# A change to a kernel

A Trainium2 kernel in Tile. Each change is traced through the code before it is run; then its result is given, and at the end why.

## The inputs

From the reference program:

~~~python
D_MODEL = 1024
BATCH = 1
SEQ = 512
DEPTH = 2
N_A = DEPTH // 2
N_B = DEPTH - N_A
PLE_DIM = 256
N_HEADS = 16
HEAD_DIM = 64
ROPE_DIM = 32
QK_DIM = HEAD_DIM + ROPE_DIM
Q_LORA = 384
KV_LORA = 256
MIX_WIDTH = N_HEADS * HEAD_DIM
MLA_IN = Q_LORA + KV_LORA + ROPE_DIM + MIX_WIDTH
SB_IN = 2 * MIX_WIDTH
ROPE_THETA = 10000.0
Q_BLOCK = 128
EPS = 1e-6
kernel_name = "yoco_mla_stickbreaking_hybrid"
_drawn_inputs = setup_inputs
def setup_inputs(seed: int = 0) -> dict:
    key = jax.random.key(seed)
    ks = jax.random.split(key, 24)
    def w(k, shape, fan_in):
        return jax.random.normal(k, shape, jnp.float32) * (fan_in ** -0.5)
    def gain(k, shape):
        return 1.0 + 0.02 * jax.random.normal(k, shape, jnp.float32)
    x = jax.random.normal(ks[0], (BATCH, SEQ, D_MODEL), jnp.float32)
    p = jax.random.normal(ks[1], (DEPTH, BATCH, SEQ, PLE_DIM), jnp.float32)
    offs = jax.random.randint(ks[2], (BATCH, 1), 0, 1024, dtype=jnp.int32)
    positions = offs + jnp.arange(SEQ, dtype=jnp.int32)[None, :]
    return {
        "x": x,
        "p": p,
        "positions": positions,
        "mla_ln_g": gain(ks[3], (N_A, D_MODEL)),
        "mla_w_in": w(ks[4], (N_A, D_MODEL, MLA_IN), D_MODEL),
        "mla_q_norm_g": gain(ks[5], (N_A, Q_LORA)),
        "mla_kv_norm_g": gain(ks[6], (N_A, KV_LORA)),
        "mla_w_q_up": w(ks[7], (N_A, Q_LORA, N_HEADS * QK_DIM), Q_LORA),
        "mla_w_kv_up": w(ks[8], (N_A, KV_LORA, N_HEADS * 2 * HEAD_DIM), KV_LORA),
        "mla_q_head_g": gain(ks[9], (N_A, QK_DIM)),
        "mla_k_head_g": gain(ks[10], (N_A, QK_DIM)),
        "mla_w_out": w(ks[11], (N_A, MIX_WIDTH, D_MODEL), MIX_WIDTH),
        "kv_ln_g": gain(ks[12], (D_MODEL,)),
        "w_kv_shared": w(ks[13], (D_MODEL, 2 * MIX_WIDTH), D_MODEL),
        "sb_ln_g": gain(ks[14], (N_B, D_MODEL)),
        "sb_w_in": w(ks[15], (N_B, D_MODEL, SB_IN), D_MODEL),
        "sb_w_out": w(ks[16], (N_B, MIX_WIDTH, D_MODEL), MIX_WIDTH),
        "ple_w_proj": w(ks[17], (DEPTH, PLE_DIM, D_MODEL), PLE_DIM),
        "ple_w_gate": w(ks[18], (DEPTH, D_MODEL, D_MODEL), D_MODEL),
    }
def setup_inputs(seed=0):
    import zlib
    import numpy as np
    out = dict(_drawn_inputs(seed))
    spreads = {}
    factors = {'mla_ln_g': 8.0,
     'mla_q_norm_g': 8.0,
     'mla_kv_norm_g': 8.0,
     'mla_q_head_g': 8.0,
     'mla_k_head_g': 8.0,
     'kv_ln_g': 8.0,
     'sb_ln_g': 8.0}
    for name, (base, spread) in spreads.items():
        noise = np.random.default_rng([zlib.crc32(name.encode()), seed]).standard_normal(out[name].shape)
        drawn = base * np.exp(spread * noise) if base else spread * noise
        out[name] = __import__('jax').numpy.asarray(drawn.astype(out[name].dtype))
    for name, factor in factors.items():
        out[name] = (out[name] * factor).astype(out[name].dtype)
    return out
~~~

## The kernel

This version passes the check below. Parts that the changes do not touch are left out, as marked.

~~~python
from contextlib import contextmanager
import concourse.bass as bass
from concourse import mybir
from concourse.masks import make_identity
F32 = mybir.dt.float32
F32R = mybir.dt.float32r
BF16 = mybir.dt.bfloat16
I32 = mybir.dt.int32
AF = mybir.ActivationFunctionType
ALU = mybir.AluOpType
AX = mybir.AxisListType
PSUM = bass.MemoryType.PSUM
DRAM = bass.MemoryType.DRAM
P = 128
S = 512
D = 1024
NK = D // P
NT = S // P
NH = 16
HD = 64
RD = 32
QK = HD + RD
QL = 384
KL = 256
GH = 4
NG = NH // GH
EPS = 1e-6
NEG = -1.0e30
NCOL = 29
C_LN, C_QN, C_KVN, C_KVLN, C_SBLN = 0, 8, 11, 13, 21
INV_FREQ = [1.0, 0.5623413324356079, 0.3162277638912201, 0.17782793939113617, 0.10000000149011612,
# ... lines 32 to 34 left out
PTC = 11 * P
WARM = 10
MLA_LEAD = (4, 4, 2)
MLA_PRIO = (50, 50, 50, 50)
MLA_FILL = (0, 100)
SB_PREP = 60
GATES = (4, 1, 1, 2, 0)
HALVES = (0, 0, 2, 6)
EMBEDS = (0, 8, 9)
SPREAD = "gst"
SPREAD_PLE = "gstt"
def _two_pi_parts():
    import math
    rest = 2.0 * math.pi
    parts = []
    for _ in range(2):
        e = math.floor(math.log2(abs(rest)))
        q = 2.0 ** (e - 11)
        c = round(rest / q) * q
        parts.append(c)
        rest -= c
    parts.append(rest)
    return parts
def f32(ap):
    return ap.bitcast(F32)
def trunk_kernel(tc, A):
    from contextlib import ExitStack
    with ExitStack() as ctx:
        Trunk(ctx, tc, A).run()
class Trunk:
    def __init__(self, ctx, tc, A):
        self.tc, self.nc, self.A = tc, tc.nc, A
        self.cp = ctx.enter_context(tc.tile_pool(name="cp", bufs=1))
        self.sp = ctx.enter_context(tc.tile_pool(name="sp", bufs=1))
        self.pp = ctx.enter_context(tc.tile_pool(name="pp", bufs=1, space=PSUM))
        self.dp = ctx.enter_context(tc.tile_pool(name="dp", bufs=1, space=DRAM))
        self.n = 0
        self.lin = False
        self.last_pe = None
    BUFS = {"A": 8, "B": 10, "qk": 8, "hat": 6, "gate": 8, "v": 2, "f": 6, "e": 12, "ws": 3, "wh": 2, "wl": 2, "R": 1,
            "sm": 16, "smg": 3, "g": 2, "s": 2, "t": 3, "o": 1}
    def t(self, shape, dt, tag):
        self.n += 1
        return self.sp.tile(shape, dt, tag=tag, name=f"{tag}{self.n}", bufs=self.BUFS[tag])
    def ps(self, shape, tag):
        self.n += 1
        return self.pp.tile(shape, F32, tag=tag, name=f"{tag}{self.n}", bufs=self.BUFS[tag])
    @contextmanager
    def pri(self, d):
        self.tc.cur_priority += d
        yield
        self.tc.cur_priority -= d
    def gps(self, shape):
        tag = self.cyc[0]
        self.cyc = self.cyc[1:] + tag
        return self.ps(shape, tag)
    def const(self, shape, dt, name):
        return self.cp.tile(shape, dt, tag=name, name=name)
    def pe(self, ins):
        if self.lin:
            if self.last_pe is not None:
                self.tc.add_manual_dep(ins.ins, self.last_pe.name,
                                       mybir.DependencyInfo(mybir.DependencyClass.NoSync, mybir.DependencyReason.DATA),
                                       reason="order")
            self.last_pe = ins.ins
        return ins
    def mm(self, *a, **kw):
        return self.pe(self.nc.tensor.matmul(*a, **kw))
    def tr(self, *a):
        return self.pe(self.nc.tensor.transpose(*a))
    def mm3(self, ps, wh, wl, xh, xl, first, last):
        mm = self.mm
        mm(ps, lhsT=wh, rhs=xh, start=first, stop=False)
        mm(ps, lhsT=wh, rhs=xl, start=False, stop=False)
        mm(ps, lhsT=wl, rhs=xh, start=False, stop=last)
    def split_w(self, src, shape, lo_engine=None):
        nc = self.nc
        lo_engine = lo_engine or self.lo_engine
        wh = self.t(shape, F32R, "wh")
        wl = self.t(shape, F32R, "wl")
        nc.scalar.copy(out=wh, in_=src)
        lo_engine.tensor_tensor(out=wl, in0=src, in1=f32(wh), op=ALU.subtract)
        return wh, wl
    def load_w(self, src, shape):
        ws = self.t(shape, F32, "ws")
        self.nc.sync.dma_start(out=ws, in_=src)
        return ws
    def split_act(self, src, tag, scale=None, lo_engine=None):
        nc = self.nc
        if tag == "A":
# ... lines 125 to 134 left out
        return hi, lo
    def gemm(self, w_dram, acts, evac, first=None):
        for m in range(w_dram.shape[0]):
            self.gemm_chunk(w_dram[m], m, acts, evac, k0=first(m) if first else 0)
    def gemm_chunk(self, *args, **kw):
        for _ in self.gemm_gen(*args, **kw):
            pass
    def gemm_gen(self, w_dram, m, acts, evac, gain=None, k0=0, k1=NK, parts=1, fine=False):
        nc = self.nc
        nk = k1 - k0
        with self.pri(-self.wp):
            ws = self.load_w(w_dram[:, k0:k1], [P, nk, P])
            lo_engine = None
            if gain is not None:
                nc.gpsimd.tensor_tensor(out=ws, in0=ws, in1=gain.unsqueeze(2).to_broadcast((P, nk, P)), op=ALU.mult)
                lo_engine = self.sb_lo
            wh, wl = self.split_w(ws, [P, nk, P], lo_engine)
        w = S // parts
        for i in range(parts):
            cs = slice(i * w, (i + 1) * w)
            ps = self.gps([P, w])
            for k in range(nk):
                xh, xl = acts[k0 + k]
                with self.pri(self.mp):
                    self.mm3(ps, wh[:, k], wl[:, k], xh[:, cs], xl[:, cs], k == 0, k == nk - 1)
                if (fine or k == NK // 2 - 1) and k < nk - 1:
                    yield
            with self.pri(-self.wp):
                evac(m, ps, cs) if parts > 1 else evac(m, ps)
    def row_of(self, col):
        nc = self.nc
        ps = self.ps([P, S], "o")
        for t in range(NT):
            nc.tensor.transpose(ps[:, t * P:(t + 1) * P], col[:, t:t + 1].to_broadcast((P, P)), self.ident)
        r = self.t([P, S], F32, "R")
        nc.scalar.copy(out=r, in_=ps)
        return r
    def setup(self):
        nc, A = self.nc, self.A
        self.maskb = self.const([P, S], BF16, "maskb")
        nc.vector.memset(self.maskb, 0.0)
        idle = self.maskb[:, 0:S - P]
        wps = self.ps([P, S - P], "t")
        nc.scalar.activation(self.const([P, 1], F32, "tbl"), idle[:, 0:1], AF.Square)
        for _ in range(WARM):
            nc.tensor.matmul(wps, lhsT=idle[:, 0:P], rhs=idle, start=True, stop=True)
        self.ident = self.const([P, P], F32, "ident")
        make_identity(nc, self.ident)
        self.ones = self.const([P, P], F32, "ones")
        nc.vector.memset(self.ones, 1.0)
        self.mhalf = self.const([P, 1], F32, "mhalf")
        nc.vector.memset(self.mhalf, -0.5)
        self.mask = self.const([P, S], BF16, "mask")
        nc.gpsimd.memset(self.mask, 0.0)
        nc.gpsimd.affine_select(out=self.mask[:, S - P:S], in_=self.mask[:, S - P:S], pattern=[[-1, P]],
                                compare_op=ALU.is_ge, fill=NEG, base=0, channel_multiplier=1)
        nc.gpsimd.affine_select(out=self.maskb[:, S - P:S], in_=self.maskb[:, S - P:S], pattern=[[-1, P]],
                                compare_op=ALU.not_equal, fill=1.0, base=0, channel_multiplier=1)
        self.maskp = self.const([P, 3 * P], BF16, "maskp")
        nc.vector.memset(self.maskp, 0.0)
        for c in (1, 2):
            d = self.maskp[:, c * P:(c + 1) * P]
            nc.gpsimd.affine_select(out=d, in_=d, pattern=[[-1, P]], compare_op=ALU.not_equal, fill=1.0, base=0,
                                    channel_multiplier=1)
        self.pt = []
        for i in range(2):
            pair = []
            for nm in "hl":
                t = self.const([P, PTC], F32R, f"pt{nm}{i}")
                nc.vector.memset(f32(t[:, 9 * P:10 * P]), 0.0)
                pair.append(t)
            self.pt.append(pair)
    def load_small(self):
        nc, A = self.nc, self.A
        self.hg = self.const([QK, 2], F32, "hg")
        nc.sync.dma_start(out=self.hg, in_=A["head_cols"])
        self.grow = self.const([P, 2 * RD], F32, "grow")
        nc.sync.dma_start(out=self.grow, in_=A["rope_gains"].to_broadcast((P, 2 * RD)))
        self.pos = self.const([P, NT], I32, "pos")
        nc.sync.dma_start(out=self.pos, in_=A["positions"])
    def rope_tables(self):
        nc = self.nc
        v = nc.vector
        H = RD // 2
# ... lines 219 to 256 left out
    def rope(self, out, x, ct, st):
        nc = self.nc
        H = RD // 2
        t1 = self.t(list(x.shape), F32, "f")
        if len(x.shape) == 4:
            ct, st = [a.unsqueeze(2).to_broadcast(x.shape) for a in (ct, st)]
        lo, hi = [(slice(None),) * (len(x.shape) - 1) + (q,) for q in (slice(0, H), slice(H, RD))]
        nc.gpsimd.tensor_tensor(out=t1[lo], in0=x[hi], in1=st[lo], op=ALU.mult)
        nc.gpsimd.tensor_tensor(out=t1[hi], in0=x[lo], in1=st[hi], op=ALU.mult)
        nc.gpsimd.tensor_tensor(out=out, in0=x, in1=ct, op=ALU.mult)
        nc.gpsimd.tensor_tensor(out=out, in0=out, in1=t1, op=ALU.add)
    def mla_in(self):
        nc, A = self.nc, self.A
        gc = self.const([P, NCOL], F32, "gc")
        self.gc = gc
        MC = (QL + KL) // P
        tags = "ggssttt"
        acc = [self.ps([P, S], x) for x in tags[:MC]]
        xacts = []
        sqx = self.t([P, S], F32, "f")
        xss = []
        def square(k):
            if k == 0:
                nc.scalar.activation(sqx, xss[k], AF.Square)
            else:
                sq = self.t([P, S], F32, "f")
                nc.scalar.activation(sq, xss[k], AF.Square)
                nc.gpsimd.tensor_tensor(out=sqx, in0=sqx, in1=sq, op=ALU.add)
# ... lines 285 to 311 left out
        self.xacts = xacts
# ... lines 313 to 323 left out
                nc.scalar.activation(s2, acc[m], AF.Square)
                nc.gpsimd.tensor_tensor(out=sqs[-1], in0=sqs[-1], in1=s2, op=ALU.add)
        self.cq, self.ckv = lats[:QL // P], lats[QL // P:]
        sps = self.ps([P, 3, NT], "o")
        for i, sq in enumerate([sqx] + sqs):
            for t in range(NT):
                nc.tensor.matmul(sps[:, i, t:t + 1], lhsT=sq[:, t * P:(t + 1) * P], rhs=self.ones[:, 0:1],
# ... lines 331 to 335 left out
        vx, vq, vkv, exx, euq, t0, skv2, krc = [w[:, i] for i in range(8)]
# ... lines 337 to 340 left out
        v.tensor_scalar(out=euq, in0=vq, scalar1=EPS, scalar2=None, op0=ALU.mult)
        self.euq = euq
        sx = self.const([P, 2, NT], F32, "sxkv")
        nc.gpsimd.tensor_tensor(out=sx[:, 0], in0=vx, in1=self.mhalf.to_broadcast((P, NT)), op=ALU.pow)
        nc.gpsimd.tensor_tensor(out=sx[:, 1], in0=vkv, in1=self.mhalf.to_broadcast((P, NT)), op=ALU.pow)
        self.sx, self.skv = sx[:, 0], sx[:, 1]
        v.scalar_tensor_tensor(out=skv2, in0=self.skv, scalar=1.0 / QK, in1=self.skv, op0=ALU.mult, op1=ALU.mult)
        self.skv2 = skv2
        self.R1 = self.row_of(self.sx)
# ... lines 350 to 355 left out
    def k_rope(self):
        nc, v = self.nc, self.nc.vector
        t0, krc = self.krw
        ws = self.load_w(self.A["w_r"], [P, NK, RD])
        wr = self.t([P, NK, 2 * RD], F32R, "wh")
        nc.scalar.copy(out=wr[:, :, 0:RD], in_=ws)
        v.tensor_tensor(out=wr[:, :, RD:2 * RD], in0=ws, in1=f32(wr[:, :, 0:RD]), op=ALU.subtract)
        kt = self.ps([2 * RD, S], "t")
        for k in range(NK):
            for i, x in enumerate(self.xacts[k]):
                nc.tensor.matmul(kt, lhsT=wr[:, k], rhs=x, start=(k == 0 and i == 0), stop=(k == NK - 1 and i == 1))
        krt = self.t([2 * RD, S], F32, "f")
        nc.scalar.copy(out=krt, in_=kt)
        kps = self.ps([P, NT, 2 * RD], "t")
        for t in range(NT):
            nc.tensor.transpose(kps[:, t], krt[:, t * P:(t + 1) * P], self.ident[0:2 * RD, 0:2 * RD])
        kr = self.const([P, NT, RD], F32, "kr")
        nc.scalar.copy(out=kr, in_=kps[:, :, RD:2 * RD])
        v.tensor_tensor(out=kr, in0=kps[:, :, 0:RD], in1=kr, op=ALU.add)
        ksq = self.t([P, NT, RD], F32, "f")
        v.tensor_tensor(out=ksq, in0=kr, in1=kr, op=ALU.mult)
        v.tensor_reduce(t0, ksq, axis=AX.X, op=ALU.add)
        v.tensor_tensor(out=krc, in0=self.sx, in1=self.sx, op=ALU.mult)
        v.scalar_tensor_tensor(out=krc, in0=krc, scalar=1.0 / QK, in1=t0, op0=ALU.mult, op1=ALU.mult)
        v.tensor_scalar(out=krc, in0=krc, scalar1=EPS, scalar2=None, op0=ALU.add)
        self.krc = krc
        self.rope_tables()
        self.krot = self.const([P, NT, RD], F32, "krot")
        self.rope(self.krot, kr, *self.tabs[1])
    def gate_raw(self, R, tag):
        def evac(m, ps):
            g = self.t([P, S], F32, tag)
            self.nc.vector.tensor_tensor(out=g, in0=ps, in1=R, op=ALU.mult)
            self.gates[m] = g
        return evac
    def silu(self, m):
        nc = self.nc
        sg = self.t([P, S], F32, "f")
        nc.scalar.activation(sg, self.gates[m], AF.Sigmoid)
        nc.gpsimd.tensor_tensor(out=self.gates[m], in0=self.gates[m], in1=sg, op=ALU.mult)
    def gated(self, m):
        o = self.outs[m]
        e = self.nc.gpsimd if m < NK - 1 else self.nc.vector
        e.tensor_tensor(out=o, in0=o, in1=self.gates[m], op=ALU.mult)
        self.og[m] = self.split_act(o, "A")
    def mla_group(self, g, res):
        nc, A, v = self.nc, self.A, self.nc.vector
# ... lines 403 to 406 left out
        sm = self.t([P, 8, NT * GH], F32, "smg")
        ssq, uq, rq, ssk, uk, rk, fa, fb = [sm[:, i] for i in range(8)]
        for t in range(NT):
            ts = slice(t * P, (t + 1) * P)
            ps = self.gps([P, GH * QK])
            for k in range(3):
                ch, cl = self.cq[k]
                with self.pri(self.mp):
                    self.mm3(ps, ch[:, ts], cl[:, ts], wqh[:, k], wql[:, k], k == 0, k == 2)
            sq = self.t([P, GH, QK], F32, "f")
            nc.scalar.activation(sq, ps, AF.Square)
            for i in range(2):
# ... lines 419 to 422 left out
        b4 = lambda a: a.unsqueeze(2).to_broadcast((P, NT, GH))
        r4 = lambda a: a.rearrange("p (t h) -> p t h", t=NT)
        v.scalar_tensor_tensor(out=r4(uq), in0=r4(ssq), scalar=1.0 / QK, in1=b4(self.euq), op0=ALU.mult, op1=ALU.add)
        nc.gpsimd.tensor_tensor(out=rq, in0=uq, in1=self.mhalf.to_broadcast((P, NT * GH)), op=ALU.pow)
        v.tensor_scalar(out=uq, in0=rq, scalar1=-1.0, scalar2=None, op0=ALU.mult)
        for i, q in enumerate(qn):
            self.rope(q[:, :, :, HD:QK], q[:, :, :, HD:QK], *self.tabs[0])
# ... lines 430 to 434 left out
        V = self.t([P, NT, GH, 2 * HD], F32R, "v")
        for t in range(NT):
            ts = slice(t * P, (t + 1) * P)
            ps = self.gps([P, 2, GH, HD])
            for k in range(2):
                ch, cl = self.ckv[k]
                with self.pri(self.mp):
                    self.mm3(ps, ch[:, ts], cl[:, ts], wkh[:, k], wkl[:, k], k == 0, k == 1)
            sq = self.t([P, GH, HD], F32, "f")
            nc.scalar.activation(sq, ps[:, 0], AF.Square)
            for i in range(2):
# ... lines 446 to 449 left out
                yield
        v.tensor_tensor(out=r4(uk), in0=r4(ssk), in1=b4(self.skv2), op=ALU.mult)
        v.tensor_tensor(out=r4(uk), in0=r4(uk), in1=b4(self.krc), op=ALU.add)
        nc.gpsimd.tensor_tensor(out=rk, in0=uk, in1=self.mhalf.to_broadcast((P, NT * GH)), op=ALU.pow)
        v.tensor_tensor(out=r4(fa), in0=r4(rk), in1=b4(self.skv), op=ALU.mult)
        v.tensor_tensor(out=r4(fb), in0=r4(rk), in1=b4(self.sx), op=ALU.mult)
        eng = v if g < NG - 1 else nc.gpsimd
# ... lines 457 to 463 left out
    def v_evac(self, V, ps, scale):
        nc = self.nc
        hi, lo, src = V[:, :, 0:HD], V[:, :, HD:2 * HD], ps
        nc.scalar.activation(hi, src, AF.Copy, scale=scale)
        nc.vector.scalar_tensor_tensor(out=lo, in0=src, scalar=scale, in1=f32(hi), op0=ALU.mult, op1=ALU.subtract)
    def head_t(self, src, hh, scale):
        nc = self.nc
        ps = self.ps([QK, S], "t")
        for t in range(NT):
            nc.tensor.transpose(ps[:, t * P:(t + 1) * P], src[hh // 2][:, t, hh % 2], self.ident)
        hi = self.t([QK, S], F32R, "qk")
        lo = self.t([QK, S], F32R, "qk")
        if scale is None:
# ... lines 477 to 481 left out
        return hi, lo
    def pt_evac(self, h, u, e, e0=None):
        nc = self.nc
        pt = self.pt[h % 2]
        if u == 0:
            blocks = [(e, c) for c in (2, 0, 1)] if e0 is None else [(e0, 0), (e, 0), (e, 1)]
        else:
            blocks = [(e, c) for c in (1, 0, 2, 3)[:u + 2]]
        ps = self.ps([P, len(blocks), P], "t")
        for i, (src, c) in enumerate(blocks):
            self.tr(ps[:, i], src[:, c * P:(c + 1) * P], self.ident)
        if u == 0:
            views = [x[:, 0:3 * P].rearrange("p (i q) -> p i q", q=P) for x in pt]
        else:
            views = [x[:, 3 * P:PTC].rearrange("p (i q) -> p i q", q=2 * P)[:, 0:u + 2, (u - 1) * P:u * P] for x in pt]
        nc.scalar.copy(out=views[0], in_=ps)
        nc.vector.tensor_tensor(out=views[1], in0=ps, in1=f32(views[0]), op=ALU.subtract)
    def av(self, h, V):
        nc = self.nc
        pt = self.pt[h % 2]
        hh = h % GH
        ps = self.ps([P, S], "o")
        for c in range(NT):
            q0 = (0, 1, 2, 2)[c] * P
            for i, x in enumerate(pt):
                if c == 0:
                    rhs = x[:, 0:10 * P].rearrange("p (i q) -> p i q", q=5 * P)[:, :, 0:2 * P]
                else:
                    rhs = x[:, (2, 7, 9)[c - 1] * P:(5, 9, 11)[c - 1] * P]
                self.mm(ps[:, q0:S], lhsT=V[:, c, hh], rhs=rhs,
                                 start=(c == 0 and i == 0), stop=(c == NT - 1 and i == 1))
        main, rest = (slice(0, HD), slice(HD, P)) if h % 2 == 0 else (slice(HD, P), slice(0, HD))
        if h % 2 == 0:
            self.outs[h // 2] = self.t([P, S], F32, self.out_tag)
        tmp = self.outs[h // 2]
        nc.scalar.copy(out=tmp[main], in_=ps[rest])
        nc.vector.tensor_tensor(out=tmp[main], in0=ps[main], in1=tmp[main], op=ALU.add)
    def mla_prep(self, h, qn, kn, sm, V):
        hh = h % GH
        return self.head_t(qn, hh, self.hs) + self.head_t(kn, hh, None) + (sm, V)
    def mla_front(self, h, j, qh, ql, kh, kl, sm, V):
        nc, v = self.nc, self.nc.vector
        n = (j + 1) * P
        nn = max(n, 2 * P)
        js = slice(j * P, n)
        ps = self.ps([P, S], "s")
        self.mm3(ps[:, 0:nn], qh[:, js], ql[:, js], kh[:, 0:nn], kl[:, 0:nn], True, True)
        e = self.t([P, S], F32, "e")
        st = self.t([P, 4], F32, "sm")
        v.tensor_tensor_reduce(out=e[:, 0:n], in0=ps[:, 0:n], in1=self.mask[:, S - n:S], scale=1.0, scalar=-3.0e38,
                               op0=ALU.add, op1=ALU.max, accum_out=st[:, 0:1])
        i = j * GH + h % GH
        v.tensor_scalar(out=st[:, 1:2], in0=st[:, 0:1], scalar1=sm[:, 1, i:i + 1], scalar2=None, op0=ALU.mult)
        nc.scalar.activation(e[:, 0:n], e[:, 0:n], AF.Exp, bias=st[:, 1:2], scale=sm[:, 2, i:i + 1],
                             accum_out=st[:, 2:3])
        v.reciprocal(out=st[:, 3:4], in_=st[:, 2:3])
        if j >= (2 if h < NH // 2 else 0):
            nc.gpsimd.tensor_scalar(out=e[:, 0:n], in0=e[:, 0:n], scalar1=st[:, 3:4], scalar2=1.0,
                                    op0=ALU.mult, op1=ALU.mult)
        else:
            v.tensor_scalar(out=e[:, 0:n], in0=e[:, 0:n], scalar1=st[:, 3:4], scalar2=None, op0=ALU.mult)
        return e
    def sb_group(self, g, res):
        nc, A, v = self.nc, self.A, self.nc.vector
        ks, qs = {}, {}
        def k_evac(m, ps):
            r = self.t([P, S], F32, "f")
            v.tensor_tensor(out=r, in0=ps, in1=self.R2, op=ALU.mult)
            ks[m] = self.split_act(r, "B")
        def q_evac(m, ps):
            qs[m] = self.split_act(ps, "qk")
        gkv = self.gc[:, C_KVLN:C_KVLN + NK]
        gsb = self.gc[:, C_SBLN:C_SBLN + NK]
        for m in (2 * g, 2 * g + 1):
            yield from self.gemm_gen(A["w_k"][m], m, self.x2, k_evac, gkv, fine=True)
            yield
        for m in (2 * g, 2 * g + 1):
            yield from self.gemm_gen(A["w_sq"][m], m, self.x2, q_evac, gsb, fine=True)
            yield
        V = self.t([P, NT, GH, 2 * HD], F32R, "v")
        res[:] = [qs, ks, V]
        halves = []
# ... lines 564 to 579 left out
    def sb_scores(self, u, qs, ks):
        ps = [self.ps([P, S], "s") for _ in range(2)]
        parts = [(1, 0, 2), (0, 2, 2)] if u == 0 else [(u + 1, 0, u + 2)]
        terms = [(qs[0], ks[0]), (qs[0], ks[1]), (qs[1], ks[0])]
        for j, c0, nb in parts:
            for i, (q, k) in enumerate(terms):
                for hh in range(2):
                    rows = slice(hh * HD, (hh + 1) * HD)
                    self.mm(ps[hh][:, c0 * P:(c0 + nb) * P], lhsT=q[rows, j * P:(j + 1) * P],
                            rhs=k[rows, 0:nb * P], start=i == 0, stop=i == 2, tile_position=(hh * HD, 0))
        return ps
# ... lines 591 to 612 left out
    def sb_layer(self, windows, pair):
        NU = 3
        GS = NU * GH // 2
        N = NU * NH // 2
        bs, ready = {}, None
        for i in range(N + 2):
            n, gen = windows[min(i // GS, len(windows) - 1)]
            turns = GS if i < N else 2
            step = i % GS if i < N else i - N
            quota = n * (step + 1) // turns - n * step // turns
            marks = [quota * x // 6 for x in range(7)]
            def fill(a, z):
                for _ in range(marks[z] - marks[a]):
                    next(gen, None)
            if i < N:
                m, u = divmod(i, NU)
                qs, ks, V = self.groups[i // GS]
                bs[i] = self.sb_front(u, self.sb_scores(u, qs[m], ks[m]))
            fill(0, 1)
            if ready is not None:
                self.av(2 * ready, self.groups[ready // 2][2])
            fill(1, 3)
            b = i - 1
            if 0 <= b < N:
                e = bs.pop(b)
                self.pt_evac(2 * (b // NU), b % NU, e[0])
            fill(3, 4)
            if ready is not None:
                self.av(2 * ready + 1, self.groups[ready // 2][2])
                pair(ready)
                ready = None
            fill(4, 5)
            if 0 <= b < N:
                self.pt_evac(2 * (b // NU) + 1, b % NU, e[1])
                if b % NU == NU - 1:
                    ready = b // NU
            fill(5, 6)
            if i < N and i % GS == GS - 1 or i == N + 1:
                for _ in gen:
                    pass
    def pp_gemm(self, i, halves=(0, 1), early="B", fine=False):
        nc, A = self.nc, self.A
        pacts = []
        ps = self.load_w(A["pT"][i], [P, 2, S])
        for k in range(2):
            pacts.append(self.split_act(ps[:, k], "B"))
        if halves[0] == 0:
            self.ppt = [None] * NK
        for half in halves:
            if half:
                big = self.t([P, NK // 2, S], F32, "v")
            wh, wl = self.split_w(self.load_w(A["w_pp"][i, half], [P, 4, 2, P]), [P, 4, 2, P])
            for mc in range(4):
                ps = self.gps([P, S])
                for k in range(2):
                    xh, xl = pacts[k]
                    self.mm3(ps, wh[:, mc, k], wl[:, mc, k], xh, xl, k == 0, k == 1)
                    if fine and k == 0:
                        yield
                o = self.t([P, S], F32, early) if half == 0 else big[:, mc]
                nc.scalar.copy(out=o, in_=ps)
                self.ppt[half * 4 + mc] = o
                if fine or mc % 2:
                    yield
    def out_half(self, m, w_out, resid, tag):
        nc = self.nc
        def evac(m, ps):
            xs = self.t([P, S], F32, "f")
            nc.sync.dma_start(out=xs, in_=resid[m])
            self.part[m] = self.t([P, S], F32, tag)
            nc.vector.tensor_tensor(out=self.part[m], in0=ps, in1=xs, op=ALU.add)
        self.gemm_chunk(w_out[m], m, self.og, evac, k0=0, k1=NK // 2)
    def out_ple(self, i, w_out, resid, w_gate, finish, last_parts):
        nc, A, v = self.nc, self.A, self.nc.vector
        x1 = [None] * NK
        big = self.t([P, NK // 2, S], F32, "v")
        full = [big[:, m] if m < NK // 2 else self.t([P, S + 8], F32, "e")[:, 0:S] for m in range(NK)]
        def evac(m, ps):
            src = self.part.get(m)
            if src is None:
                src = self.t([P, S], F32, "f")
                nc.sync.dma_start(out=src, in_=resid[m])
            v.tensor_tensor(out=full[m], in0=ps, in1=src, op=ALU.add)
            x1[m] = self.split_act(full[m], ("qk", "gate"))
        self.lo_engine = v
        self.gemm(w_out, self.og, evac, lambda m: NK // 2 if m in self.part else 0)
        def evac2(m, ps, cs=slice(0, S)):
            g = self.t([P, S], F32, "f")[:, cs]
            nc.scalar.activation(g, ps, AF.Sigmoid)
            e = v if m == NK - 1 else nc.gpsimd
            e.tensor_tensor(out=g, in0=g, in1=self.ppt[m][:, cs], op=ALU.mult)
            v.tensor_tensor(out=g, in0=g, in1=full[m][:, cs], op=ALU.add)
            finish(m, g, cs)
        for m in range(NK):
            self.gemm_chunk(w_gate[m], m, x1, evac2, parts=last_parts if m == NK - 1 else 1)
    def layer(self, windows, prep, front, pair, prep_lead, lead, av_lag, off):
        hp = self.tc.high_priority
        heads, es = {}, {}
        NS = NH * NT
        GS = GH * NT
        done = [0] * NG
        for i in range(-prep_lead, NS + lead + av_lag):
            ip = i + prep_lead
            if ip < NS:
                g = ip // GS
                if ip % NT == 0:
                    with hp(offset=off[0]):
                        heads[ip // NT] = prep(ip // NT, *self.groups[g])
                n, gen = windows[g]
                while done[g] * GS < n * (ip % GS + 1):
                    next(gen, None)
                    done[g] += 1
                if ip % GS == GS - 1:
                    for _ in gen:
                        pass
            if 0 <= i < NS:
                with hp(offset=off[1]):
                    es[i] = front(i // NT, i % NT, *heads[i // NT])
            b = i - lead
            if 0 <= b < NS:
                h, j = divmod(b, NT)
                if j > 0:
                    with hp(offset=off[2]):
                        self.pt_evac(h, j - 1, es.pop(b), es.pop(b - 1) if j == 1 else None)
            c = b - av_lag
            if 0 <= c < NS and c % NT == NT - 1:
                h = c // NT
                with hp(offset=off[3]):
                    self.av(h, heads[h][-1])
                if h % 2:
                    pair(h // 2)
    def chain(self, *parts):
        for p in parts:
            if callable(p):
                p()
                yield
            else:
                yield from p
                yield
    def run(self):
        nc, A, v = self.nc, self.A, self.nc.vector
        self.lo_engine = nc.vector
        self.cyc = "g"
        self.wp, self.mp = 0, 0
        self.sb_lo = nc.vector
        self.xres = [A["xT"][m][:, 0:S] for m in range(NK)]
        self.setup()
        self.mla_in()
        self.gates, self.outs, self.og = [[None] * NK for _ in range(3)]
        self.groups = [[] for _ in range(NG)]
        self.out_tag = "f"
        self.part = {}
        def half(m):
            self.out_half(m, A["w_o"][0], self.xres, "gate" if m < NK // 2 else "hat")
        def gate1(m, act):
            yield from self.gemm_gen(A["w_g"][m], m, self.xacts, self.gate_raw(self.R1, "gate"))
            if act:
                self.silu(m)
        def silus():
            for m in range(GATES[0], NK):
                self.silu(m)
        grp = lambda g: self.mla_group(g, self.groups[g])
        self.k_rope()
        self.cyc = SPREAD
        for _ in grp(0):
            pass
        for m in range(GATES[0]):
            for _ in gate1(m, True):
                pass
        windows = []
        self.ppg = self.pp_gemm(0)
        m0 = GATES[0]
        for w in range(NG):
            parts, n = [], 0
            if w + 1 < NG:
                parts.append(grp(w + 1))
                n += 8
            for m in range(m0, m0 + GATES[w + 1]):
                parts.append(gate1(m, False))
                n += 2
            if m0 < NK and m0 + GATES[w + 1] == NK:
                parts.append(silus)
                n += 1
            m0 += GATES[w + 1]
            for m in range(sum(HALVES[:w]), sum(HALVES[:w + 1])):
                parts.append(lambda m=m: half(m))
                n += 1
            if w == NG - 1:
                pg = lambda: next(self.ppg, None)
                for x in EMBEDS:
                    parts.insert(x, pg)
                    n += 1
            windows.append((n, self.chain(*parts)))
        self.cyc = "g"
        self.wp, self.mp = MLA_FILL
        self.lo_engine = nc.gpsimd
        self.layer(windows, self.mla_prep, self.mla_front, self.gated, *MLA_LEAD, MLA_PRIO)
        self.cyc = SPREAD_PLE
        self.wp, self.mp = 0, 0
        for _ in self.ppg:
            pass
        x2d = self.dp.tile([NK, P, S], F32, tag="x2d", name="x2d")
        self.x2 = [None] * NK
        sqx = self.t([P, S], F32, "f")
        def fin0(m, x, cs):
            nc.sync.dma_start(out=x2d[m], in_=x)
            self.x2[m] = self.split_act(x, "A")
            if m == 0:
                nc.scalar.activation(sqx, x, AF.Square)
            else:
                sq = self.t([P, S], F32, "f")
                nc.scalar.activation(sq, x, AF.Square)
                nc.gpsimd.tensor_tensor(out=sqx, in0=sqx, in1=sq, op=ALU.add)
        self.out_ple(0, A["w_o"][0], self.xres, A["w_pg"][0], fin0, 1)
        for _ in self.pp_gemm(1, (0,), "hat"):
            pass
        sps = self.ps([P, NT], "o")
        for t in range(NT):
            nc.tensor.matmul(sps[:, t:t + 1], lhsT=sqx[:, t * P:(t + 1) * P], rhs=self.ones[:, 0:1],
                             start=True, stop=True)
        r2 = self.const([P, NT], F32, "r2")
        v.tensor_scalar(out=r2, in0=sps, scalar1=1.0 / D, scalar2=EPS, op0=ALU.mult, op1=ALU.add)
        nc.gpsimd.tensor_tensor(out=r2, in0=r2, in1=self.mhalf.to_broadcast((P, NT)), op=ALU.pow)
        self.r2 = r2
        self.R2 = self.row_of(r2)
        self.qsc = self.const([P, 2, NT], F32, "qsc")
        for i, x in enumerate((-(HD ** -0.5), HD ** -0.5)):
            v.tensor_scalar(out=self.qsc[:, i], in0=r2, scalar1=x, scalar2=None, op0=ALU.mult)
        self.gates, self.outs, self.og = [[None] * NK for _ in range(3)]
        self.groups = [[] for _ in range(NG)]
        self.out_tag = "gate"
        gsb = self.gc[:, C_SBLN:C_SBLN + NK]
        def gate2(m):
            yield from self.gemm_gen(A["w_sg"][m], m, self.x2, self.gate_raw(self.R2, "f"), gsb, fine=True)
            self.silu(m)
            if m in ready:
                self.gated(m)
        ready = set()
        def pair2(m):
            ready.add(m)
            if self.gates[m] is not None:
                self.gated(m)
        grp = lambda g: self.sb_group(g, self.groups[g])
        self.cyc = SPREAD
        for _ in grp(0):
# ... lines 858 to 860 left out
        windows = [(48, grp(1)),
                   (57, self.chain(gate2(0), grp(2))),
                   (57, self.chain(gate2(1), grp(3))),
                   (48, self.chain(*[gate2(m) for m in range(2, NK)])),
                   (8, self.pp_gemm(1, (1,), fine=True))]
        self.lin, self.wp = True, SB_PREP
        self.sb_layer(windows, pair2)
        self.lin, self.wp = False, 0
        self.cyc = SPREAD_PLE
        def fin1(m, x, cs):
            nc.sync.dma_start(out=A["out"][m][:, cs], in_=x)
        self.out_ple(1, A["w_o"][1], x2d, A["w_pg"][1], fin1, 2)
# ... lines 873 to 876 left out
    def wst(w):
        k, m = w.shape
        return c(w.reshape(k // P, P, m // P, P).transpose(2, 1, 0, 3))
    def cols(g):
        return g.reshape(-1, P).T
# ... lines 882 to 904 left out
def kernel(**inputs):
# ... lines 906 to 911 left out
    A = {}
    for n, a in arrays.items():
        A[n] = nc.dram_tensor(f"in_{n}", a.shape, mybir.dt.from_np(a.dtype), kind="ExternalInput").ap()
    A["out"] = nc.dram_tensor("out", [NK, P, S], F32, kind="ExternalOutput").ap()
# ... lines 916 to 921 left out
~~~

## The check

Each version is built for the chip and then run in the instruction-level simulator with its race detector on. The run must end, and the outputs must be finite and agree with the reference within bounds. A version can fail by a data race, a semaphore race, a deadlock, NaN or inf, wrong values, a read of memory that it has not written, or a refusal by the build. The simulator fills memory that was never written with NaN and refuses most reads of bytes that still belong to an earlier tile. Tile gives a tile its slot at its first write; tiles of one tag take their slots in the order in which the code first writes them, while other ready work may be reordered; a deadlock over slots is found when the kernel is built.

## Change 1, to the kernel above

~~~diff
--- before.py
+++ after.py
@@ -35,14 +35,10 @@
 PTC = 11 * P
 WARM = 10
 MLA_LEAD = (4, 4, 2)
-MLA_PRIO = (50, 50, 50, 50)
-MLA_FILL = (0, 100)
+MLA_PREP = 60
 SB_PREP = 60
-GATES = (4, 1, 1, 2, 0)
-HALVES = (0, 0, 2, 6)
-EMBEDS = (0, 8, 9)
 SPREAD = "gst"
-SPREAD_PLE = "gstt"
+SPREAD_PLE = "gsttt"
 def _two_pi_parts():
     import math
     rest = 2.0 * math.pi
@@ -71,8 +67,8 @@
         self.n = 0
         self.lin = False
         self.last_pe = None
-    BUFS = {"A": 8, "B": 10, "qk": 8, "hat": 6, "gate": 8, "v": 2, "f": 6, "e": 12, "ws": 3, "wh": 2, "wl": 2, "R": 1,
-            "sm": 16, "smg": 3, "g": 2, "s": 2, "t": 3, "o": 1}
+    BUFS = {"A": 8, "B": 10, "qk": 8, "hat": 6, "gate": 8, "v": 2, "f": 6, "e": 8, "ws": 3, "wh": 3, "wl": 3, "R": 1,
+            "sm": 16, "smg": 3, "g": 2, "s": 2, "t": 4}
     def t(self, shape, dt, tag):
         self.n += 1
         return self.sp.tile(shape, dt, tag=tag, name=f"{tag}{self.n}", bufs=self.BUFS[tag])
@@ -139,7 +135,7 @@
     def gemm_chunk(self, *args, **kw):
         for _ in self.gemm_gen(*args, **kw):
             pass
-    def gemm_gen(self, w_dram, m, acts, evac, gain=None, k0=0, k1=NK, parts=1, fine=False):
+    def gemm_gen(self, w_dram, m, acts, evac, gain=None, k0=0, k1=NK, parts=1):
         nc = self.nc
         nk = k1 - k0
         with self.pri(-self.wp):
@@ -155,15 +151,14 @@
             ps = self.gps([P, w])
             for k in range(nk):
                 xh, xl = acts[k0 + k]
-                with self.pri(self.mp):
-                    self.mm3(ps, wh[:, k], wl[:, k], xh[:, cs], xl[:, cs], k == 0, k == nk - 1)
-                if (fine or k == NK // 2 - 1) and k < nk - 1:
+                self.mm3(ps, wh[:, k], wl[:, k], xh[:, cs], xl[:, cs], k == 0, k == nk - 1)
+                if k < nk - 1:
                     yield
             with self.pri(-self.wp):
                 evac(m, ps, cs) if parts > 1 else evac(m, ps)
     def row_of(self, col):
         nc = self.nc
-        ps = self.ps([P, S], "o")
+        ps = self.ps([P, S], "t")
         for t in range(NT):
             nc.tensor.transpose(ps[:, t * P:(t + 1) * P], col[:, t:t + 1].to_broadcast((P, P)), self.ident)
         r = self.t([P, S], F32, "R")
@@ -324,7 +319,7 @@
                 nc.scalar.activation(s2, acc[m], AF.Square)
                 nc.gpsimd.tensor_tensor(out=sqs[-1], in0=sqs[-1], in1=s2, op=ALU.add)
         self.cq, self.ckv = lats[:QL // P], lats[QL // P:]
-        sps = self.ps([P, 3, NT], "o")
+        sps = self.ps([P, 3, NT], "t")
         for i, sq in enumerate([sqx] + sqs):
             for t in range(NT):
                 nc.tensor.matmul(sps[:, i, t:t + 1], lhsT=sq[:, t * P:(t + 1) * P], rhs=self.ones[:, 0:1],
@@ -411,8 +406,9 @@
             ps = self.gps([P, GH * QK])
             for k in range(3):
                 ch, cl = self.cq[k]
-                with self.pri(self.mp):
-                    self.mm3(ps, ch[:, ts], cl[:, ts], wqh[:, k], wql[:, k], k == 0, k == 2)
+                self.mm3(ps, ch[:, ts], cl[:, ts], wqh[:, k], wql[:, k], k == 0, k == 2)
+                if k < 2:
+                    yield
             sq = self.t([P, GH, QK], F32, "f")
             nc.scalar.activation(sq, ps, AF.Square)
             for i in range(2):
@@ -438,8 +434,9 @@
             ps = self.gps([P, 2, GH, HD])
             for k in range(2):
                 ch, cl = self.ckv[k]
-                with self.pri(self.mp):
-                    self.mm3(ps, ch[:, ts], cl[:, ts], wkh[:, k], wkl[:, k], k == 0, k == 1)
+                self.mm3(ps, ch[:, ts], cl[:, ts], wkh[:, k], wkl[:, k], k == 0, k == 1)
+                if k == 0:
+                    yield
             sq = self.t([P, GH, HD], F32, "f")
             nc.scalar.activation(sq, ps[:, 0], AF.Square)
             for i in range(2):
@@ -470,7 +467,7 @@
         nc = self.nc
         ps = self.ps([QK, S], "t")
         for t in range(NT):
-            nc.tensor.transpose(ps[:, t * P:(t + 1) * P], src[hh // 2][:, t, hh % 2], self.ident)
+            self.tr(ps[:, t * P:(t + 1) * P], src[hh // 2][:, t, hh % 2], self.ident)
         hi = self.t([QK, S], F32R, "qk")
         lo = self.t([QK, S], F32R, "qk")
         if scale is None:
@@ -500,7 +497,7 @@
         nc = self.nc
         pt = self.pt[h % 2]
         hh = h % GH
-        ps = self.ps([P, S], "o")
+        ps = self.ps([P, S], "t")
         for c in range(NT):
             q0 = (0, 1, 2, 2)[c] * P
             for i, x in enumerate(pt):
@@ -553,10 +550,10 @@
         gkv = self.gc[:, C_KVLN:C_KVLN + NK]
         gsb = self.gc[:, C_SBLN:C_SBLN + NK]
         for m in (2 * g, 2 * g + 1):
-            yield from self.gemm_gen(A["w_k"][m], m, self.x2, k_evac, gkv, fine=True)
+            yield from self.gemm_gen(A["w_k"][m], m, self.x2, k_evac, gkv)
             yield
         for m in (2 * g, 2 * g + 1):
-            yield from self.gemm_gen(A["w_sq"][m], m, self.x2, q_evac, gsb, fine=True)
+            yield from self.gemm_gen(A["w_sq"][m], m, self.x2, q_evac, gsb)
             yield
         V = self.t([P, NT, GH, 2 * HD], F32R, "v")
         res[:] = [qs, ks, V]
@@ -650,7 +647,7 @@
             if i < N and i % GS == GS - 1 or i == N + 1:
                 for _ in gen:
                     pass
-    def pp_gemm(self, i, halves=(0, 1), early="B", fine=False):
+    def pp_gemm(self, i, halves=(0, 1), early="B"):
         nc, A = self.nc, self.A
         pacts = []
         ps = self.load_w(A["pT"][i], [P, 2, S])
@@ -667,13 +664,12 @@
                 for k in range(2):
                     xh, xl = pacts[k]
                     self.mm3(ps, wh[:, mc, k], wl[:, mc, k], xh, xl, k == 0, k == 1)
-                    if fine and k == 0:
+                    if k == 0:
                         yield
                 o = self.t([P, S], F32, early) if half == 0 else big[:, mc]
                 nc.scalar.copy(out=o, in_=ps)
                 self.ppt[half * 4 + mc] = o
-                if fine or mc % 2:
-                    yield
+                yield
     def out_half(self, m, w_out, resid, tag):
         nc = self.nc
         def evac(m, ps):
@@ -681,7 +677,7 @@
             nc.sync.dma_start(out=xs, in_=resid[m])
             self.part[m] = self.t([P, S], F32, tag)
             nc.vector.tensor_tensor(out=self.part[m], in0=ps, in1=xs, op=ALU.add)
-        self.gemm_chunk(w_out[m], m, self.og, evac, k0=0, k1=NK // 2)
+        yield from self.gemm_gen(w_out[m], m, self.og, evac, k0=0, k1=NK // 2)
     def out_ple(self, i, w_out, resid, w_gate, finish, last_parts):
         nc, A, v = self.nc, self.A, self.nc.vector
         x1 = [None] * NK
@@ -705,55 +701,53 @@
             finish(m, g, cs)
         for m in range(NK):
             self.gemm_chunk(w_gate[m], m, x1, evac2, parts=last_parts if m == NK - 1 else 1)
-    def layer(self, windows, prep, front, pair, prep_lead, lead, av_lag, off):
-        hp = self.tc.high_priority
+    def mla_layer(self, windows, pair):
+        prep_lead, lead, av_lag = MLA_LEAD
         heads, es = {}, {}
         NS = NH * NT
         GS = GH * NT
-        done = [0] * NG
         for i in range(-prep_lead, NS + lead + av_lag):
             ip = i + prep_lead
-            if ip < NS:
-                g = ip // GS
-                if ip % NT == 0:
-                    with hp(offset=off[0]):
-                        heads[ip // NT] = prep(ip // NT, *self.groups[g])
-                n, gen = windows[g]
-                while done[g] * GS < n * (ip % GS + 1):
+            w = min(ip // GS, len(windows) - 1)
+            n, gen = windows[w]
+            turns = GS if w < NG else lead + av_lag
+            step = ip - w * GS
+            quota = n * (step + 1) // turns - n * step // turns
+            marks = [quota * x // 4 for x in range(5)]
+            def fill(a):
+                for _ in range(marks[a + 1] - marks[a]):
                     next(gen, None)
-                    done[g] += 1
-                if ip % GS == GS - 1:
-                    for _ in gen:
-                        pass
+            if ip < NS and ip % NT == 0:
+                heads[ip // NT] = self.mla_prep(ip // NT, *self.groups[ip // GS])
+            fill(0)
             if 0 <= i < NS:
-                with hp(offset=off[1]):
-                    es[i] = front(i // NT, i % NT, *heads[i // NT])
+                es[i] = self.mla_front(i // NT, i % NT, *heads[i // NT])
+            fill(1)
             b = i - lead
             if 0 <= b < NS:
                 h, j = divmod(b, NT)
                 if j > 0:
-                    with hp(offset=off[2]):
-                        self.pt_evac(h, j - 1, es.pop(b), es.pop(b - 1) if j == 1 else None)
+                    self.pt_evac(h, j - 1, es.pop(b), es.pop(b - 1) if j == 1 else None)
+            fill(2)
             c = b - av_lag
             if 0 <= c < NS and c % NT == NT - 1:
                 h = c // NT
-                with hp(offset=off[3]):
-                    self.av(h, heads[h][-1])
+                self.av(h, heads[h][-1])
                 if h % 2:
                     pair(h // 2)
+            fill(3)
+            if w < NG and step == GS - 1 or i == NS + lead + av_lag - 1:
+                for _ in gen:
+                    pass
     def chain(self, *parts):
         for p in parts:
-            if callable(p):
-                p()
-                yield
-            else:
-                yield from p
-                yield
+            yield from p
+            yield
     def run(self):
         nc, A, v = self.nc, self.A, self.nc.vector
         self.lo_engine = nc.vector
         self.cyc = "g"
-        self.wp, self.mp = 0, 0
+        self.wp = 0
         self.sb_lo = nc.vector
         self.xres = [A["xT"][m][:, 0:S] for m in range(NK)]
         self.setup()
@@ -763,54 +757,29 @@
         self.out_tag = "f"
         self.part = {}
         def half(m):
-            self.out_half(m, A["w_o"][0], self.xres, "gate" if m < NK // 2 else "hat")
-        def gate1(m, act):
-            yield from self.gemm_gen(A["w_g"][m], m, self.xacts, self.gate_raw(self.R1, "gate"))
-            if act:
-                self.silu(m)
-        def silus():
-            for m in range(GATES[0], NK):
+            return self.out_half(m, A["w_o"][0], self.xres, "gate" if m < NK // 2 else "hat")
+        def gates(*ms, silu=()):
+            for m in ms:
+                yield from self.gemm_gen(A["w_g"][m], m, self.xacts, self.gate_raw(self.R1, "gate"))
+                yield
+            for m in silu:
                 self.silu(m)
         grp = lambda g: self.mla_group(g, self.groups[g])
         self.k_rope()
         self.cyc = SPREAD
         for _ in grp(0):
             pass
-        for m in range(GATES[0]):
-            for _ in gate1(m, True):
-                pass
-        windows = []
-        self.ppg = self.pp_gemm(0)
-        m0 = GATES[0]
-        for w in range(NG):
-            parts, n = [], 0
-            if w + 1 < NG:
-                parts.append(grp(w + 1))
-                n += 8
-            for m in range(m0, m0 + GATES[w + 1]):
-                parts.append(gate1(m, False))
-                n += 2
-            if m0 < NK and m0 + GATES[w + 1] == NK:
-                parts.append(silus)
-                n += 1
-            m0 += GATES[w + 1]
-            for m in range(sum(HALVES[:w]), sum(HALVES[:w + 1])):
-                parts.append(lambda m=m: half(m))
-                n += 1
-            if w == NG - 1:
-                pg = lambda: next(self.ppg, None)
-                for x in EMBEDS:
-                    parts.insert(x, pg)
-                    n += 1
-            windows.append((n, self.chain(*parts)))
+        windows = [(45, self.chain(gates(0, 1), grp(1), gates(2, silu=(0, 1, 2)))),
+                   (45, self.chain(gates(3, 4), grp(2), gates(5, silu=(3, 4, 5)))),
+                   (46, self.chain(gates(6, 7, silu=(6, 7)), grp(3), half(0), half(1))),
+                   (30, self.chain(*[half(m) for m in range(2, NK)])),
+                   (17, self.pp_gemm(0))]
         self.cyc = "g"
-        self.wp, self.mp = MLA_FILL
+        self.lin, self.wp = True, MLA_PREP
         self.lo_engine = nc.gpsimd
-        self.layer(windows, self.mla_prep, self.mla_front, self.gated, *MLA_LEAD, MLA_PRIO)
+        self.mla_layer(windows, self.gated)
+        self.lin, self.wp = False, 0
         self.cyc = SPREAD_PLE
-        self.wp, self.mp = 0, 0
-        for _ in self.ppg:
-            pass
         x2d = self.dp.tile([NK, P, S], F32, tag="x2d", name="x2d")
         self.x2 = [None] * NK
         sqx = self.t([P, S], F32, "f")
@@ -826,7 +795,7 @@
         self.out_ple(0, A["w_o"][0], self.xres, A["w_pg"][0], fin0, 1)
         for _ in self.pp_gemm(1, (0,), "hat"):
             pass
-        sps = self.ps([P, NT], "o")
+        sps = self.ps([P, NT], "t")
         for t in range(NT):
             nc.tensor.matmul(sps[:, t:t + 1], lhsT=sqx[:, t * P:(t + 1) * P], rhs=self.ones[:, 0:1],
                              start=True, stop=True)
@@ -843,7 +812,7 @@
         self.out_tag = "gate"
         gsb = self.gc[:, C_SBLN:C_SBLN + NK]
         def gate2(m):
-            yield from self.gemm_gen(A["w_sg"][m], m, self.x2, self.gate_raw(self.R2, "f"), gsb, fine=True)
+            yield from self.gemm_gen(A["w_sg"][m], m, self.x2, self.gate_raw(self.R2, "f"), gsb)
             self.silu(m)
             if m in ready:
                 self.gated(m)
@@ -862,7 +831,7 @@
                    (57, self.chain(gate2(0), grp(2))),
                    (57, self.chain(gate2(1), grp(3))),
                    (48, self.chain(*[gate2(m) for m in range(2, NK)])),
-                   (8, self.pp_gemm(1, (1,), fine=True))]
+                   (8, self.pp_gemm(1, (1,)))]
         self.lin, self.wp = True, SB_PREP
         self.sb_layer(windows, pair2)
         self.lin, self.wp = False, 0
~~~

### Trace

1. The hunks, in order.
- Constants: `MLA_PRIO`, `MLA_FILL`, `GATES`, `HALVES` and `EMBEDS` go, `MLA_PREP = 60` comes, `SPREAD_PLE` gains a `t`.
- `BUFS`: `e` 12 to 8, `wh` and `wl` 2 to 3, PSUM `t` 3 to 4, `o` removed.
- `gemm_gen`: no `fine`, no `self.mp`, a yield after every k but the last.
- `row_of`, both `sps`, `av`: tag `o` becomes `t`.
- `mla_group`: extra yields inside its k loops.
- `head_t`: transposes go through `self.tr`.
- `sb_group`, `pp_gemm`, `gate2`: no `fine`; `pp_gemm` yields more often.
- `out_half`: becomes a generator.
- `layer` becomes `mla_layer`, with quotas and four fills per step.
- `chain`: generators only.
- `run`: five MLA windows, all gate chunks now inside them, `self.lin` on during MLA.

2. PSUM space. Tags are g 2, s 2, t 4, so 8 banks; the old sum was 2+2+3+1 = 8. `mla_in` takes `"ggssttt"[:5]`, one `t`, and `sps` takes another. Every printed `"o"` has been renamed. The omitted lines of `mla_in`, `mla_group`, `sb_front` and `sb_group` cannot be checked for a further `"o"` or a `self.mp`.

3. SBUF space. `e` slots hold `[P, S + 8]` floats, 2080 bytes, so four fewer free 8320. One more `wh` and `wl` slot costs 2 x 4608 = 9216 if the q weights are `[P, 3, 384]`. Net growth is about 896 bytes. The total cannot be formed because the `A` and `hat` shapes are left out; the growth is small.

4. Loop range of `mla_layer`. i runs from -4 to 69 and ip from 0 to 73. w is 0..3 for ip 0..63 and 4 for ip 64..73. In w = 4, `turns` is 6 but step reaches 9, so the quotas sum past 17. Is that a fault? `next(gen, None)` on a finished generator returns None, and i == 69 drains the last one. Closed.

5. Are the groups filled in time? At ip = 16 `mla_prep(4, *self.groups[1])` runs. `w < NG and step == GS - 1` drained window 0 at ip = 15, and `grp(1)` is in it. The same holds at ip 32 and 48. Closed.

6. Are the gates present for `gated(m)`? `pair(m)` runs at c = 8m + 7, ip = 8m + 17: ip 17, 25, 33, 41, 49, 57, 65, 73. Gates 0..2 and their silus end at ip 15, 3..5 by ip 31, and 6..7 by ip 47. All are earlier, and in each window the silu is traced after its evacuation. Closed.

7. `half(0)` reads `acts[k0 + k]` with `self.og` for k 0..3, so `og[3]` must exist at trace time; otherwise unpacking None fails. `og[3]` is set at ip 41, step 9 of window 2. Calls needed first: `gates(6, 7)` 7+1+7+1 yields and one from `chain`, 17 in all. The printed part of `grp(3)` gives 8 q yields and 4 k yields, plus the partly hidden ones. With the old weight of 8 per group those are 7, giving 19 and 1 from `chain`. `half(0)` starts at call 38. Calls through step 9 number 46*10//16 = 28. Even without the hidden yields, `half(0)` starts at call 31 and reads k = 3 at call 34, after step 9. Closed.

8. Is there a slot deadlock under `lin`? PE order is now code order, so a PE instruction must not wait on a slot whose last reader is a later PE instruction. V has two slots. `grp(2)` in window 1 first writes V[2] after 17 + 12 + 1 yields, at call 31. V[0] is last read by `av(3)`, c = 15, ip = 25, step 9. Through step 10, 45*11//16 = 30 calls have run; call 31 falls in step 11. In window 2, 46*11//16 = 31, so call 31 falls in step 10, again after step 9. This rests on 7 hidden yields in `mla_group`. With none in the q part the write would be call 27, in step 9 before `av`. The window weights 45, 45, 46 agree with the larger count: 17+20+9 = 46 and 17+20+8 = 45. Closed, by a small margin.

9. `e` in the MLA part. At front i, tiles i..i-4 live, and also i-5 when its head is at j = 1. That is at most 6, against 8 slots. `out_ple` holds 4. In the stickbreaking part `bs` holds one earlier pair while `sb_front` makes another; its temporaries are left out, so the need there is unknown.

10. `qk`: a head takes 4 tiles. At ip = 4h, `head_t` of head h follows the last front of head h-2 (i = 4h-5), leaving 8 live in 8 slots. Closed by that order, the front of head h-2 before the prep of head h.

11. `gate`: the eight gates fill 8 slots. `half(0)` evacuates after step 9, when `gated(0)` to `gated(3)` have freed four; parts 0..3 take exactly those. `hat` carries parts 4..7. Assuming four hat tiles per group, two are free, and heads 12 and 13 at ip 48 and 52 free two more. `half(6)` is calls 17..20 of a 30-call window, reaching 20 at step 10, ip 58. Later than ip 52. Closed on that count.

12. `A`: `gated(0)` at ip 17 may want an `A` slot while `xacts` is read until gate 7. Does that block PE? Gate 7 matmuls need only `wh`, `wl` and a `g` bank. They end with call 16 of window 2, at ip 37. Their evacuation uses `gate`, not `A`. Meanwhile `outs[0..3]` hold at most 4 of 6 `f` slots, and the `sq` and rope tiles are short-lived. The first PE reader of `og` is `half(0)`, after gate 7. Closed.

13. `av` on tag `t`: the bank is read by `scalar.copy` and the vector add directly after, before the next `t` tiles are needed. No `t` tile is held over a yield in the MLA windows because `self.cyc = "g"`. A chunk suspended mid-accumulation has its own bank, so another group's `start=True` cannot clear its bits; the Trainium skill's PSUM page says the clear covers the whole bank.

14. `pp_gemm(0)` is traced from ip 64. Its `B` tiles, 4 + 4 of 10, come after `grp(3)` has read `cq` and `ckv`. Its `v` tile takes the slot of V[2], last read by `av(11)` at ip 57. Closed.

15. `last_pe` at the start of the stickbreaking layer names the last MLA matmul, an earlier instruction, so the edge makes no cycle. `self.lin` is off for `out_ple`. `pt` order is kept: `av(h)` at b = 4h+5 precedes `pt_evac(h+2, 0)` at b = 4h+9.

16. Weighing. No printed line gives a fault. The riskiest new access is the first write of V[2] under a fixed PE order, closed by `av(3)` at step 9 against call 31 at step 11. What stays open is `e` at 8 inside the unseen `sb_front`, and the hidden tags. The forecast is a pass; a slot deadlock is the next candidate.

Verdict before the run: it passes the check (chance of passing: 77 in 100).

### Result

The version passed the check. It also gave the right result on a Trainium2 chip.

## Why change 1 passed

A near version deadlocked:

~~~text
DeadlockException: Deadlock detected!
Tile A249_1282 (needed by I-1283, InstTensorCopy from kernel.py::126) is waiting for a slot of tag 'A' of pool 'sp' (bufs=8); all of that tag's slots are held by A10_124, A17_156, A22_184, A28_213, A34_242, A40_271, A46_300, A52_329.
Tile v279_1411 (needed by I-1424, InstActivation from kernel.py::462) is waiting for a slot of tag 'v' of pool 'sp' (bufs=2); all of that tag's slots are held by v101_612, v146_815.
Tile g293_1480 (needed by I-1481, InstMatmult from kernel.py::98) is waiting for a slot of tag 'g' of pool 'pp' (bufs=2); all of that tag's slots are held by g280_1412, g285_1437.
[cut]
~~~

From that version to this one (the hunks that bear on the fault; 5 others are left out):

~~~diff
--- before.py
+++ after.py
@@ -757,9 +759,9 @@
         def half(m):
             return self.out_half(m, A["w_o"][0], self.xres, "gate" if m < NK // 2 else "hat")
-        def gates(*ms):
+        def gates(*ms, silu=()):
             for m in ms:
                 yield from self.gemm_gen(A["w_g"][m], m, self.xacts, self.gate_raw(self.R1, "gate"))
                 yield
-            for m in ms:
+            for m in silu:
                 self.silu(m)
         grp = lambda g: self.mla_group(g, self.groups[g])
@@ -768,7 +770,7 @@
         for _ in grp(0):
             pass
-        windows = [(45, self.chain(grp(1), gates(0, 1, 2))),
-                   (45, self.chain(grp(2), gates(3, 4, 5))),
-                   (46, self.chain(grp(3), gates(6, 7), half(0), half(1))),
+        windows = [(45, self.chain(gates(0, 1), grp(1), gates(2, silu=(0, 1, 2)))),
+                   (45, self.chain(gates(3, 4), grp(2), gates(5, silu=(3, 4, 5)))),
+                   (46, self.chain(gates(6, 7, silu=(6, 7)), grp(3), half(0), half(1))),
                    (30, self.chain(*[half(m) for m in range(2, NK)])),
                    (17, self.pp_gemm(0))]
~~~

The easiest place to break is the third `V = self.t([P, NT, GH, 2 * HD], F32R, "v")`, which has 2 slots while `self.lin` fixes matmul order. The code gives the rule: a matmul may not need a slot that only a later matmul frees.

In window 1, `gates(3, 4)` and `chain` give 17 yields. The printed q loop gives 8, and the V loop gives 1 before its first evacuation. Without hidden q yields the first write is in call 27, in step 9's `fill(2)`, just before `av(3)`. With four hidden ones it is call 31, in step 11, after `av(3)` at ip 25. The hidden count is not printed.

The near version puts `grp(2)` first. Its write then comes at call 10 to 14, in steps 3 or 4. The message shows `v279_1411` waiting for `v101_612` and `v146_815`. Both `g` banks, `g280_1412` and `g285_1437`, likely wait for evacuations into that tile, and the matmul needing `g293_1480` stands before `av(3)`. The cycle closes. `A249_1282` waits for the eight `xacts` tiles, which gate 7 still has to read. That wait alone is no cycle, and it also exists in the passing version, where `gates(6, 7, ...)` heads window 2 and is reached.

Five other hunks between the two versions are not printed, and the reordering was not run alone.

The trace in hindsight. The forecast was right. Step 8 decided it: it found the `v` slot under fixed matmul order, and the near version's message names that tag. Recounted, 45*11//16 = 30, call 31 falls in step 11, and `av(3)` is traced at ip 25, step 9. Window 2 gives 46*11//16 = 31, so step 10, after `av(7)` at ip 41. Step 8 rested on 7 further yields per group whose lines or conditions are left out, four of them taken to be in the q part. Step 11 assumed four `hat` tiles per group, and step 3 guessed the q weight shape. The pass settles the open doubts of steps 2, 3 and 9: no hidden use of tag `o` or `self.mp` broke the build, SBUF fits, and 8 `e` slots suffice in the stickbreaking part.

To carry over. When matmul order is chained and background work is spread over steps, count the call that first writes each reused slot and check that its slot's last matmul reader is traced earlier than any matmul that needs that write, directly or through a bank.
